# A change to a kernel

A Trainium2 kernel in Tile. Each change is traced through the code before it is run; then its result is given, and at the end why.

## The inputs

From the reference program:

~~~python
D_MODEL = 1024
BATCH = 1
SEQ = 256
DEPTH = 2
HEAD_DIM = 64
N_HEADS_MIX = 4
W_MIX = N_HEADS_MIX * HEAD_DIM
N_MIXERS = 4
QBLK = 128
ROPE_THETA = 500000.0
ROPE_DIMS = HEAD_DIM // 4
EPS = 1e-6
NEG = -1e30
BIG = 1e30
NSA_CMP_LEN = 32
NSA_CMP_STRIDE = 16
NSA_CMP_HIDDEN = 2 * HEAD_DIM
NSA_SEL_LEN = 64
NSA_TOPN = 16
NSA_WINDOW = 512
DIL_CONFIGS = ((128, 1), (512, 4), (2048, 16))
FOX_BIAS_INIT = 2.0
D_FF = 2816
N_EXPERTS = 8
TOP_K = 2
N_DENSE_LAYERS = (DEPTH + 1) // 2
N_MOE_LAYERS = DEPTH // 2
IN_SIZES = (W_MIX, 6 * HEAD_DIM, 3 * N_HEADS_MIX, 3 * W_MIX, 3 * W_MIX, 3 * W_MIX, N_HEADS_MIX, N_MIXERS * D_MODEL)
IN_COLS = sum(IN_SIZES)
POS_OFFSET_MAX = 4096
kernel_name = 'hybrid_nsa_dilated_stickbreak_fox_moe'
~~~

The reference program's inputs, by name, type and shape:

~~~text
x: float32 [1, 256, 1024]
c: float32 [1, 1024]
positions: int32 [1, 256]
w_ada: float32 [2, 1024, 6144]
b_ada: float32 [2, 6144]
norm_mix: float32 [2, 1024]
norm_ffn: float32 [2, 1024]
w_in: float32 [2, 1024, 7056]
qk_gain: float32 [2, 8, 64]
nsa_pe_k: float32 [2, 32, 64]
nsa_pe_v: float32 [2, 32, 64]
nsa_ck_w1: float32 [2, 2048, 128]
nsa_ck_w2: float32 [2, 128, 64]
nsa_cv_w1: float32 [2, 2048, 128]
nsa_cv_w2: float32 [2, 128, 64]
fox_bias: float32 [2, 4]
w_branch: float32 [2, 4, 256, 1024]
w_out: float32 [2, 1024, 1024]
ffn_w1: float32 [1, 1024, 2816]
ffn_w3: float32 [1, 1024, 2816]
ffn_w2: float32 [1, 2816, 1024]
router_w: float32 [1, 1024, 8]
moe_w1: float32 [1, 8, 1024, 2816]
moe_w3: float32 [1, 8, 1024, 2816]
moe_w2: float32 [1, 8, 2816, 1024]
~~~

## The kernel

This version passes the check below. Parts that the changes do not touch are left out, as marked.

~~~python
import math
from collections import deque
from contextlib import ExitStack
import numpy as np
import concourse.bass as bass
import concourse.tile as tile
from concourse import mybir
from concourse._compat import with_exitstack
F32 = mybir.dt.float32
F32R = mybir.dt.float32r
I32 = mybir.dt.int32
U32 = mybir.dt.uint32
AF = mybir.ActivationFunctionType
OP = mybir.AluOpType
AX = mybir.AxisListType
PSUM = bass.MemoryType.PSUM
P = 128
D = 1024
S = 256
L = 2
KD = D // P
NH = 4
DH = 64
FF = 2816
# ... lines 25 to 30 stand in the diff
ADA_MIX = (((0, 2), (0, 4), (0, 3)), ((1, 4), (1, 3)))
ADA_FFN = ((1, 1), (1, 0))
STEP_MIX = (14.0, 18.0)
# ... lines 34 to 76 left out
def _consts():
# ... lines 78 to 101 left out
    put("iota", np.arange(256)[None, :])
    put("sel", (i[:, None] % 32) == np.arange(32)[None, :])
    inv = np.float32(500000.0) ** (-np.arange(0, 16, 2, dtype=np.float32) / np.float32(16))
    put("inv", inv[None, :])
    put("iota8", np.arange(8)[None, :])
    return c
class Stream:
    def __init__(self, clk, plan):
        self.clk, self.plan = clk, plan
        self.free = deque()
        self.lanes = {}
        self.loaded = {}
        self.nload = 0
        self.index = {}
        self.pieces = []
# ... lines 117 to 123 stand in the diff
        self.done = {}
        self.wring = deque()
        self.look = -1
        self.limit = {}
        self.naux = 0
    def add_slots(self, pool, names, last=None):
        for n in names:
            self.limit[n] = len(self.plan) if last is None else self.index[last]
            self.free.append((pool, n))
# ... lines 133 to 139 stand in the diff
        return self.lanes.setdefault(name, (deque(), deque()))
    def request(self, key, ap, lane="aux"):
        self.lane(lane)[0].append((key, ap))
        self.issue()
    def move(self, lane, last=None):
        free = self.lane(lane)[1]
        while free:
            self.add_slots(free[0][0], [free.popleft()[1]], last)
    def _load(self, key, ap, name, slot, free):
        t = slot[0].tile([P, CH], F32, name=name, tag=slot[1])
# ... lines 150 to 153 left out
        if self.plan[-1][0] == key:
# ... lines 155 to 159 left out
    def issue(self):
# ... lines 161 to 165 left out
        while self.nload < len(self.plan):
# ... lines 167 to 172 left out
            key, ap = self.plan[self.nload]
            self._load(key, ap, f"raw{self.nload}", self.free.popleft(), self.free)
            self.nload += 1
    def _release(self, key):
        _, _, slot, free = self.loaded.pop(key)
        free.append(slot)
        self.issue()
    def ensure(self, upto):
        while self.nsplit < min(upto, len(self.pieces)):
            key, h = self.pieces[self.nsplit]
            if key not in self.loaded:
# ... lines 184 to 196 stand in the diff
            self.done[self.nsplit] = (wh[:, :hn], wl[:, :hn])
            if h == 1:
                self._release(key)
            self.nsplit += 1
    def presplit(self, key, n=2):
        self.ensure(self.at[(key, 0)] + n)
    def half(self, key, h):
        p = self.at[(key, h)]
        self.ensure(p + 1)
        return self.done.pop(p)
    def halves(self, key):
        p = self.at[(key, 0)]
        for h in range(2):
            self.ensure(p + h + 1 + self.look)
            yield self.done.pop(p + h)
# ... lines 212 to 217 left out
    def raw(self, key):
        t, n = self.loaded[key][:2]
        return t[:, :n]
    def raw_done(self, key):
        self._release(key)
class Clock:
# ... lines 224 to 228 left out
        self.bufs = {}
        self.last = 0.0
# ... lines 231 to 233 left out
    def box(ap):
# ... lines 235 to 237 left out
        lo = hi = ap.offset % row if row > 1 else 0
        for st, n in q[1:]:
# ... lines 240 to 244 left out
    def tile(self, ap):
        n = ap.name
        if n not in self.tiles:
            acc = {}
            t = ap.tensor
            tag = getattr(t, "tag", None)
            if tag is not None:
                h = self.bufs.setdefault(tag, [])
                k = t.tag_meta.bufs
                if len(h) >= k:
                    acc[(0, P, 0, 1 << 30, None, True)] = max(self.tiles[h[-k]].values(), default=0.0)
                h.append(n)
            self.tiles[n] = acc
        return self.tiles[n]
# ... lines 259 to 275 left out
    def note(self, eng, op, outs, ins, tiled):
# ... lines 277 to 283 left out
        if op == "dma_start":
            self.t[eng] = start + 0.05
            if eng == "sy":
                self.bus = max(self.bus, start + 1.3) + outs[0].nbytes() / 360e3
                end = self.bus + 1.9
            else:
                end = start + 4.0
        else:
            end = self.t[eng] = start + self.cost(eng, op, outs[0], ins, tiled)
# ... lines 293 to 298 left out
        self.last = max(self.last, end)
# ... lines 300 to 317 left out
                self.clk.note(self.name, op, o, i, "tile_position" in kw)
            return r
        return call
class Weave:
# ... lines 322 to 327 left out
    def add(self, gen, first=False):
        self.threads.insert(0 if first else len(self.threads), [gen, 0.0, None])
# ... lines 330 to 332 left out
    def _step(self, th, force=False):
        gen, ready, wait = th
        t = self.clk.t
        if wait is not None and wait != "sync":
# ... lines 337 to 348 left out
        th[2] = None
        self.clk.last = 0.0
# ... lines 351 to 355 left out
        th[1] = max(th[1], self.clk.last + 0.1)
# ... lines 357 to 380 left out
        self.back = set()
# ... lines 382 to 392 left out
        while self.tail in self.back:
# ... lines 394 to 396 left out
def trunk(ctx, tc, A):
    nc = tc.nc
    clk = Clock(nc)
    pe, dv, sc, gp, sy = clk.pe, clk.dv, clk.sc, clk.gp, clk.sy
    ctx.enter_context(tc.manual_schedule())
    cpool = ctx.enter_context(tc.tile_pool(name="cpool", bufs=1))
    rpool = ctx.enter_context(tc.tile_pool(name="rpool", bufs=1))
    wpool = ctx.enter_context(tc.tile_pool(name="wpool", bufs=1))
    sm = ctx.enter_context(tc.tile_pool(name="sm", bufs=2))
    mb = ctx.enter_context(tc.tile_pool(name="mixb", bufs=1))
    psx = ctx.enter_context(tc.tile_pool(name="psx", bufs=3, space=PSUM))
    psm = ctx.enter_context(tc.tile_pool(name="psm", bufs=2, space=PSUM))
    pst = ctx.enter_context(tc.tile_pool(name="pst", bufs=2, space=PSUM))
    psa = ctx.enter_context(tc.tile_pool(name="psa", bufs=1, space=PSUM))
    def bank(pool, name, tag):
        return pool.tile([P, 512], F32, name=name, tag=tag)
    px = lambda name: bank(psx, name, "x")
    pm = lambda name: bank(psm, name, "m")
    pt = lambda name: bank(pst, name, "t")
    wv = Weave(clk)
    wv.bank = (pt("t0").tensor.tag, 2)
    pa = lambda name: bank(psa, name, "a")
    def acc_banks(name):
        return [px(f"{name}{b}") for b in range(3)] + [pa(f"{name}3")]
    plan = []
    def ko(w):
        return w.rearrange("(k p) n -> p k n", p=P)
    def add(key, ap):
        plan.append((key, ap))
    def ada_ap(key):
        _, l, s, j = key
# ... lines 428 to 461 left out
    ffn_items = with_lag([(("w1", 0, j), ("w3", 0, j)) for j in range(NF)], [("w2", 0, j) for j in range(NF)])
    pairs = [(e, j) for e in range(NE) for j in range(NF)]
    moe_items = with_lag([(("e13", e, j, 0), ("e13", e, j, 1)) for e, j in pairs], [("e2", e, j) for e, j in pairs])
    order = []
    for l in range(L):
        order += [("in", l, j) for j in range(12)] + mixf[l] + [("wo", l, j) for j in range(4)]
        order += ffn_items if l == 0 else moe_items
# ... lines 469 to 475 stand in the diff
    xT = cpool.tile([P, KD, S], F32, name="xT")
    bada = cpool.tile([P, L, 48], F32, name="bada")
    nrm = cpool.tile([P, 2, L, KD], F32, name="nrm")
# ... lines 479 to 481 left out
    posi = kp.tile([P, 2], I32, name="posi")
# ... lines 483 to 491 left out
    bp = bc.enter_context(tc.tile_pool(name="begin", bufs=1))
# ... lines 493 to 496 left out
        for s_ in (1, 0):
# ... lines 498 to 510 left out
    ident = C("ident")
    idr = cpool.tile([P, P], F32R, name="idr")
    def rsqrt(y, t, a):
        dv.tensor_scalar(t.bitcast(I32), a.bitcast(I32), 1, None, op0=OP.logical_shift_right)
        dv.tensor_scalar(y.bitcast(I32), t.bitcast(I32), -1.0, float(0x5F3759DF), op0=OP.mult, op1=OP.add)
        for _ in range(3):
# ... lines 517 to 519 left out
    def mm3(out, ah, al, bh, bl, start, stop):
        pe.matmul(out, ah, bh, start=start, stop=False)
        pe.matmul(out, ah, bl, start=False, stop=False)
        pe.matmul(out, al, bh, start=False, stop=stop)
    cact = cpool.tile([P, KD], F32, name="cact")
    sc.activation(cact, cT, AF.Tanh, scale=0.5)
    dv.scalar_tensor_tensor(cact, cact, 1.0, cT, op0=OP.add, op1=OP.mult)
    dv.tensor_scalar(cact, cact, 0.5, None, op0=OP.mult)
# ... lines 528 to 542 left out
    for s_ in range(2):
# ... lines 544 to 551 left out
    def ada_cols(q, fill=lambda: warm(WARM[0])):
        ps = pa(f"ada0{q}")
# ... lines 554 to 564 left out
        ps = pt(f"adas{q}")
# ... lines 566 to 602 left out
    class Gap:
# ... lines 604 to 609 left out
        def fill(self, n=1):
            for _ in range(n):
                if self.j == 0:
                    self.ps = px(f"adag{self.l}{self.s}")
                key = ("ada", self.l, self.s, self.j)
                w = st.raw(key).rearrange("p (k n) -> p k n", k=2)
                for k in range(2):
                    ada_mm(self.ps[:, 0:256], w[:, k], 2 * self.j + k, self.j == 0 and k == 0, self.j == 3 and k == 1)
                st.raw_done(key)
                self.j += 1
        def end(self):
            yield "sync"
            while self.j < 4:
                yield self.fill()
                yield "sync"
            row = sm.tile([P, 512], F32, name=f"adarow{self.l}{self.s}", tag="sq", bufs=3)[:, 0:256]
            dv.tensor_copy(row, self.ps[:, 0:256])
            yield "sync"
            ada_mod(self.l, self.s, row)
    def rope_tables():
# ... lines 630 to 634 left out
        kk = bp.tile([P, 2, 8], F32, name="kk")
        big = 12582912.0
        dv.tensor_scalar(kk, ang, 1.0 / (2 * math.pi), big, op0=OP.mult, op1=OP.add)
        dv.tensor_scalar(kk, kk, -big, None, op0=OP.add)
        rest = 2 * math.pi
        for bits in (6, 15, 24, None):
            cpart = np.float32(rest if bits is None else math.floor(rest * 2 ** bits) / 2 ** bits)
            rest -= float(cpart)
            dv.scalar_tensor_tensor(ang, kk, -float(cpart), ang, op0=OP.mult, op1=OP.add)
        lim = 3.1415925
        r2 = bp.tile([P, 2, 8], F32, name="r2")
        dv.tensor_scalar(kk, ang, math.pi / 2, None, op0=OP.is_gt)
        dv.tensor_scalar(r2, ang, math.pi / 2, None, op0=OP.add)
        dv.scalar_tensor_tensor(r2, kk, -2 * math.pi, r2, op0=OP.mult, op1=OP.add)
        dv.tensor_scalar(ang, ang, lim, -lim, op0=OP.min, op1=OP.max)
# ... lines 650 to 657 stand in the diff
            self.sq = []
        def feed(self, dp):
            sq = sm.tile([P, 512], F32, name=f"sq{self.tag}{dp}", tag="sq", bufs=3)
            sc.activation(sq, xT[:, 2 * dp:2 * dp + 2, :].rearrange("p a t -> p (a t)"), AF.Square)
            if dp == 1:
                gp.tensor_tensor(self.sq[0], self.sq[0], sq, op=OP.add)
            else:
                self.sq.append(sq)
            if dp == 3:
                self.ps = pm(f"nps{self.tag}")
                for n, sq in enumerate(self.sq):
                    for a in range(2):
                        for i in range(2):
                            pe.matmul(self.ps[:, i:i + 1], sq[:, a * S + i * P:a * S + (i + 1) * P], C("ones", 0, 1),
                                      start=(n + a + i == 0), stop=(n + a + i == 4))
        def feed_all(self):
            sq = [sm.tile([P, 512], F32, name=f"sq{self.tag}{n}", tag="sq", bufs=3) for n in range(3)]
# ... lines 675 to 685 left out
        def stats(self, fill=lambda: None):
# ... lines 687 to 705 left out
        def tiles(self, ds, l, which, each=None):
# ... lines 707 to 713 left out
            def first(d):
                if d % 2 == 0:
                    self.u2 = sm.tile([P, 512], F32, name=f"u{self.tag}{d}", tag="sq", bufs=3)
# ... lines 717 to 734 left out
        def finish(self, l, which, each=None):
            self.tiles(range(KD), l, which, each)
    def feat_part(ps, w, h, ks):
        wh, wl = (v.rearrange("p (k n) -> p k n", k=4) for v in w)
        for k in ks:
            for t in range(2):
                kk = h * 4 + k
                mm3(ps[:, t * S:(t + 1) * S], wh[:, k, t * P:(t + 1) * P], wl[:, k, t * P:(t + 1) * P],
                    hh[:, kk, :], hl[:, kk, :], start=(kk == 0 and t == 0), stop=(kk == KD - 1 and t == 1))
    def tok_part(ps, w, h, ks, n=256):
        wh, wl = (v.rearrange("p (k n) -> p k n", k=4) for v in w)
        for i in range(2):
            for k in ks:
                kk = h * 4 + k
# ... lines 749 to 760 left out
    def acc_chunk(key, ps4, xh, xl, first, then=None, mid=None):
# ... lines 762 to 778 left out
    def mixer(l, mb, mp, pre):
# ... lines 780 to 789 left out
        merged = mb.tile([P, KD, S], F32, name="merged")
# ... lines 791 to 799 left out
        def evac_tok(ps, c0, n):
            v = ps.rearrange("p (i n) -> p i n", i=2)
            a, b = c0, c0 + n
            if a < NQK:
                e = min(b, NQK)
                sc.activation(qk[:, :, a:e], v[:, :, 0:e - a], AF.Copy)
                sq = mp.tile([P, 2, 256], F32, name="qsq", tag="t2k", bufs=2)
# ... lines 807 to 894 left out
                Pm = mp.tile([P, 1552], F32, name="P" + name, tag="Pm", bufs=2)
# ... lines 896 to 939 left out
            Pm = mp.tile([P, 1552], F32, name="P" + name, tag="Pm", bufs=2)
# ... lines 941 to 991 left out
        def pv(mi, name, parts, extra=None):
# ... lines 993 to 1014 left out
            oh = mb.tile([P, 512], F32R, name="oh" + name, tag="oh", bufs=2)
# ... lines 1016 to 1039 left out
        def compress_hidden(kv):
# ... lines 1041 to 1043 left out
            for r in range(4):
                for g in range(4):
                    j = 4 * r + g
                    pe.matmul(ps[32 * g:32 * (g + 1), 0:P], blk[:, j, :], w[:, j, :], start=(r == 0), stop=(r == 3),
                              tile_position=(0, 32 * g))
# ... lines 1049 to 1263 left out
        half = {}
# ... lines 1265 to 1290 left out
        for it in mixf[l]:
# ... lines 1292 to 1298 left out
            else:
                mi = it[2]
                wv.until(lambda: mi in oT)
                oh, ol, kt = oT.pop(mi)
# ... lines 1303 to 1337 left out
        mh = mb.tile([P, 512], F32R, name=f"mh{l}{j}", tag="oh", bufs=2)
        ml = mb.tile([P, 512], F32R, name=f"ml{l}{j}", tag="ol", bufs=2)
        mv = merged[:, 2 * j:2 * j + 2, :].rearrange("p a t -> p (a t)")
        sc.activation(mh, mv, AF.Copy, scale=0.5)
        dv.scalar_tensor_tensor(ml, mv, 0.5, mh.bitcast(F32), op0=OP.mult, op1=OP.subtract)
# ... lines 1343 to 1352 left out
    def ffn(fp, norm_next, gap):
        banks = acc_banks("f2")
        acts = {}
        wv.add(ada_thread(ADA_FFN, STEP_FFN), True)
        def up(j):
# ... lines 1358 to 1372 left out
        def down(j):
            ah, al = acts.pop(j)
            last = j == NF - 1
            if last:
                wv.until(lambda: not wv.threads)
            acc_chunk(("w2", 0, j), banks, [ah[:, 0:S], ah[:, S:512]], [al[:, 0:S], al[:, S:512]], j == 0,
                      residual(banks, mod[(0, 5)], norm_next, gap) if last else None)
        for j in range(NF):
            up(j)
            if j:
                down(j - 1)
        down(NF - 1)
    def moe(fp, nf, gap, consts):
        ohs = sm.tile([P, D], F32R, name="ohs", tag="adarow", bufs=1)
        ohv = ohs[:, 0:512].rearrange("p (a e s) -> p a e s", a=2, e=2)
        cste, rw = consts
        us, iota = cste[:, 0:P], cste[:, P:]
        rwh = fp.tile([P, KD, NE], F32R, name="rwh")
# ... lines 1391 to 1403 stand in the diff
        flips = {}
        def flip(d):
            for (i, n), ps in flips.items():
                pe.matmul(ps[:, d % 4 * P:(d % 4 + 1) * P], (hh, hl)[n][:, d, i * P:(i + 1) * P], idr, start=True,
                          stop=True)
        def flipped(b):
            for (i, n), ps in flips.items():
                sc.activation((th, tl)[n][:, i, b * 512:(b + 1) * 512], ps, AF.Copy)
        def each(d):
            if d == 0:
                for i, n, bank_ in ((0, 0, px), (0, 1, px), (1, 0, pa), (1, 1, pt)):
                    flips[(i, n)] = bank_(f"tt{i}{n}")
            mm3(rl[0:NE, 0:S], rwh[:, d, :], rwl[:, d, :], hh[:, d, :], hl[:, d, :], start=(d == 0), stop=(d == KD - 1))
            if d < 4:
                flip(d)
        nf.finish(1, 1, each)
        flipped(0)
        lgT = sm.tile([P, 512], F32, name="lgT", tag="sq", bufs=3)[0:NE, 0:S]
        dv.tensor_copy(lgT, rl[0:NE, 0:S])
        lg = pm("lg")
        for i in range(2):
# ... lines 1425 to 1430 stand in the diff
        i8 = fp.tile([P, 2, 8], U32, name="i8")
        f8 = fp.tile([P, 2, 8], F32, name="f8")
        for i in range(2):
# ... lines 1434 to 1437 left out
        m1 = fp.tile([P, 2, NE], F32, name="m1")
        m2 = fp.tile([P, 2, NE], F32, name="m2")
        msk = fp.tile([P, 2, NE], F32, name="msk")
        gat = fp.tile([P, 2, NE], F32, name="gat")
        pos = fp.tile([P, 2, NE], F32, name="pos")
        w = fp.tile([P, 2, 2], F32, name="gw")
        io = iota[:, S:S + NE][:, None, :].to_broadcast([P, 2, NE])
        for c, mk in enumerate((m1, m2)):
            dv.tensor_tensor(mk, io, f8[:, :, c:c + 1].to_broadcast([P, 2, NE]), op=OP.is_equal)
        dv.tensor_tensor(msk, m1, m2, op=OP.add)
        ps = pm("pos")
        pe.matmul(ps[:, 0:8], us, msk[:, 0], start=True, stop=True)
# ... lines 1450 to 1465 stand in the diff
            dv.reciprocal(w[:, :, 0:1], w[:, :, 0:1])
            dv.tensor_tensor(w[:, :, 1:2], w[:, :, 1:2], w[:, :, 0:1], op=OP.mult)
            for i in range(2):
                dv.tensor_scalar(m1[:, i], m1[:, i], w[:, i, 0:1], None, op0=OP.mult)
                dv.scalar_tensor_tensor(gat[:, i], m2[:, i], w[:, i, 1:2], m1[:, i], op0=OP.mult, op1=OP.add)
# ... lines 1471 to 1509 stand in the diff
                yh = mb.tile([P, 512], F32R, name=f"yh{tag}{n}", tag="oh", bufs=2)
                yl = mb.tile([P, 512], F32R, name=f"yl{tag}{n}", tag="ol", bufs=2)
                sc.activation(yh, banks[n], AF.Copy, scale=gs[:, 0:1])
# ... lines 1513 to 1527 stand in the diff
                            sc.activation(t2[:, t * S:(t + 1) * S], ps[:, t * S:(t + 1) * S], AF.Copy,
                                          scale=mod[(1, 5)][:, 2 * b + t:2 * b + t + 1])
                        o = xT[:, 2 * b:2 * b + 2, :].rearrange("p a t -> p (a t)")
                        dv.tensor_tensor(o, o, t2, op=OP.add)
                    else:
                        for t in range(2):
                            d = 2 * b + t
                            dv.scalar_tensor_tensor(xT[:, d, :], ps[:, t * S:(t + 1) * S], mod[(1, 5)][:, d:d + 1],
# ... lines 1536 to 1610 stand in the diff
            for e in range(NE):
# ... lines 1612 to 1618 stand in the diff
                for b in range(2):
                    ps = pt(f"gx{e}{b}")
                    for j in range(4):
                        d = b * 4 + j
                        for n, (src, i) in enumerate([(s_, i_) for s_ in (th, tl) for i_ in range(2)]):
                            pe.matmul(ps[:, j * P:(j + 1) * P], src[:, i, d * P:(d + 1) * P], ohv[:, i, e % 2],
                                      start=(n == 0), stop=(n == 3))
                    dv.tensor_copy(Xx[:, b * 4:(b + 1) * 4, :].rearrange("p a s -> p (a s)"), ps)
                yb = [px(f"xy{e}{n}") for n in range(2)]
                for j in range(NF):
                    ws = []
                    for c in range(2):
                        wt = rpool.tile([P, CH], F32, name=f"xw13{e}_{j}{c}", tag=f"r{c}")
                        sy.dma_start(wt, A["moe_w13"][0, e, j, c])
                        ws.append(wt.rearrange("p (k n) -> p k n", k=4))
                    w2t = fp.tile([P, CH], F32, name=f"xw2{e}_{j}", tag="f11")
                    sy.dma_start(w2t.rearrange("p (k n) -> p k n", k=2), ko(A["moe_w2"][0, e, j * 256:(j + 1) * 256]))
                    for t in range(2):
# ... lines 1637 to 1643 stand in the diff
                        a = s
                        sc.activation(s[:, 0:P], ps[:, 0:P], AF.Silu)
                        dv.tensor_tensor(s[:, 0:P], s[:, 0:P], ps[:, P:2 * P], op=OP.mult)
                        for n in range(2):
                            pe.matmul(yb[n], a[:, 0:P], w2t[:, t * 1024 + n * 512:t * 1024 + (n + 1) * 512],
                                      start=(j == 0 and t == 0), stop=(j == NF - 1 and t == 1))
                yy = scale_y(yb, gs, f"x{e}")
                for f in scatter_steps(yy, ohT, f"x{e}", True):
# ... lines 1652 to 1659 left out
        ps = {n: px(n) for n in ("pcq", "pck", "pt0")}
# ... lines 1661 to 1702 left out
    for l in range(L):
        nf = Norm(f"f{l}")
        with ExitStack() as mc:
            mp = mc.enter_context(tc.tile_pool(name=f"mix{l}", bufs=1, reuse_waits="tile"))
            merged, half = mixer(l, mb, mp, pre if l == 0 else {})
        if l == 1:
            kc.close()
        with ExitStack() as fc:
            fp = fc.enter_context(tc.tile_pool(name=f"ffn{l}", bufs=1, reuse_waits="tile"))
            last = ("w2", 0, NF - 1) if l == 0 else None
            st.add_slots(fp, [f"f{l}{i}" for i in range(NX[l])], last)
            st.add_halves(fp, [f"f{l}{i}" for i in range(NWX[l])], last)
            st.lane("gap")[1].extend((fp, f"g{l}{i}") for i in range(4))
            if l == 1:
                consts = [fp.tile([P, NCST - NCST2], F32, name="cste"), fp.tile([P, KD, NE], F32, name="rw")]
                sy.dma_start(consts[0], A["cst"][:, NCST2:])
                sy.dma_start(consts[1], A["router_w"])
            g1 = Gap(2 * l)
# ... lines 1721 to 1731 stand in the diff
                n2 = Norm("m1")
                g2 = Gap(1)
                g2.load()
                ffn(fp, n2, g2)
                dbg("dbg_ffn0")
                st.presplit(("in", 1, 0))
                n2.stats(lambda: g2.fill(FILL[1][1]))
                g2.fill(FILL[1][2])
                st.lane("gap")[1].clear()
                n2.finish(1, 0)
                wv.add(g2.end(), True)
            else:
                moe(fp, nf, g1, consts)
def host_arrays(inputs):
# ... lines 1746 to 1759 left out
    a["b_ada"] = np.ascontiguousarray(f["b_ada"].reshape(L, 48, P).transpose(2, 0, 1))
    a["norms"] = np.stack([f[n].reshape(L, KD, P).transpose(2, 0, 1) for n in ("norm_mix", "norm_ffn")], axis=1)
# ... lines 1762 to 1764 left out
    full = np.concatenate([w[:, :, :t0], w[:, :, nt:]], axis=2)
    a["w_in"] = cols(full, full.shape[2] // 256)
    tail = w[:, :, t0:nt].reshape(L, KD, P, nt - t0).transpose(0, 2, 1, 3)
    a["w_in_tail"] = np.ascontiguousarray(tail).reshape(L, P, KD * (nt - t0))
    a["qk_gain"] = f["qk_gain"]
    kv = lambda n: np.stack([f[n.format(c)] for c in "kv"], axis=1)
    a["nsa_pe"] = kv("nsa_pe_{}").reshape(L, 2, 16, 2, DH).transpose(3, 4, 0, 1, 2).reshape(P, L, 2, 16)
    a["nsa_w2"] = kv("nsa_c{}_w2").transpose(2, 0, 1, 3)
    for n in ("nsa_ck_w1", "nsa_cv_w1", "fox_bias", "w_branch", "w_out", "ffn_w2", "moe_w2"):
# ... lines 1774 to 1781 stand in the diff
def kernel(**inputs):
    import concourse.bacc as _bacc
    from concourse.bass_utils import run_bass_kernel_spmd as _run
# ... lines 1785 to 1790 left out
    aps["out"] = nc.dram_tensor("out_0", (P, KD, S), F32, kind="ExternalOutput").ap()
# ... lines 1792 to 1794 left out
    o = np.asarray(r.results[0]["out_0"])
    return np.ascontiguousarray(o.transpose(1, 0, 2).reshape(D, S).T).reshape(1, S, D)
~~~

## The check

Each version is built for the chip and then run in the instruction-level simulator with its race detector on. The run must end, and the outputs must be finite and agree with the reference within bounds. A version can fail by a data race, a semaphore race, a deadlock, NaN or inf, wrong values, a read of memory that it has not written, or a refusal by the build. The simulator fills memory that was never written with NaN and refuses most reads of bytes that still belong to an earlier tile. Tile gives a tile its slot at its first write; tiles of one tag take their slots in the order in which the code first writes them, while other ready work may be reordered; a deadlock over slots is found when the kernel is built.

## Change 1, to the kernel above

~~~diff
--- before.py
+++ after.py
@@ -25,6 +25,8 @@
 NF = FF // 256
 NE = 8
 SLOTS = 128
+BASE, MORE = 64, 32
+RAW = ("e13", "e2")
 NEG = -1e30
 EPS = 1e-6
 CH = 2048
@@ -117,7 +119,8 @@
         for ci, (key, ap) in enumerate(plan):
             assert key not in self.index, key
             self.index[key] = ci
-            self.pieces += [(key, 0), (key, 1)]
+            if key[0] not in RAW:
+                self.pieces += [(key, 0), (key, 1)]
         self.pieces[1:3] = self.pieces[2:0:-1]
         self.at = {p: i for i, p in enumerate(self.pieces)}
         self.nsplit = 0
@@ -133,7 +136,7 @@
         self.issue()
     def add_halves(self, pool, names, last=None):
         for n in names:
-            self.limit["wh" + n] = len(self.plan) if last is None else self.index[last]
+            self.limit["w" + n] = len(self.plan) if last is None else self.index[last]
             self.wring.appendleft((pool, n))
             self.look += 1
     def lane(self, name):
@@ -184,13 +187,13 @@
                 break
             t, n = self.loaded[key][:2]
             hn = n // 2
-            while self.limit["wh" + self.wring[0][1]] < self.index[key]:
+            while self.limit["w" + self.wring[0][1]] < self.index[key]:
                 self.wring.popleft()
                 self.look -= 1
             pool, tag = self.wring[0]
             self.wring.rotate(-1)
-            wh = pool.tile([P, CH // 2], F32R, name=f"wh{self.nsplit}", tag="wh" + tag)
-            wl = pool.tile([P, CH // 2], F32R, name=f"wl{self.nsplit}", tag="wl" + tag)
+            w = pool.tile([P, CH], F32R, name=f"w{self.nsplit}", tag="w" + tag)
+            wh, wl = w[:, :CH // 2], w[:, CH // 2:]
             src = t[:, h * hn:(h + 1) * hn]
             self.clk.sc.activation(wh[:, :hn], src, AF.Copy)
             self.clk.dv.tensor_tensor(wl[:, :hn], src, wh[:, :hn].bitcast(F32), op=OP.subtract)
@@ -469,7 +472,7 @@
     for it in order:
         add_item(it)
     st = Stream(clk, plan)
-    NSLOT, NWH, NWX, NX = 3, 4, (0, 0), (4, 5)
+    NSLOT, NWH, NWX, NX = 3, 4, (0, 0), (4, 4)
     st.add_halves(wpool, [str(i) for i in range(NWH)])
     cst = cpool.tile([P, NCST0], F32, name="cst")
     cT = cpool.tile([P, KD], F32, name="cT")
@@ -650,8 +653,8 @@
         dv.tensor_scalar(r2, r2, lim, -lim, op0=OP.min, op1=OP.max)
         sc.activation(sin, ang, AF.Sin)
         sc.activation(cos, r2, AF.Sin)
-    hh = cpool.tile([P, KD, S], F32R, name="hh")
-    hl = cpool.tile([P, KD, S], F32R, name="hl")
+    hh = cpool.tile([P, KD, S], F32R, name="hh", tag="hh")
+    hl = cpool.tile([P, KD, S], F32R, name="hl", tag="hl")
     class Norm:
         def __init__(self, tag):
             self.tag = tag
@@ -1391,13 +1394,12 @@
         rwl = fp.tile([P, KD, NE], F32R, name="rwl")
         sc.activation(rwh, rw, AF.Copy)
         dv.tensor_tensor(rwl, rw, rwh.bitcast(F32), op=OP.subtract)
-        xe = mb.tile([P, 2, KD, SLOTS], F32R, name="xe", tag="merged")
-        half = lambda e: 0 if e % 2 == 0 else 1 + e // 2 % 2
         def X(e):
-            if half(e) == 2:
-                return xe[:, 0], xe[:, 1]
-            c = slice(half(e) * SLOTS, (half(e) + 1) * SLOTS)
-            return hh[:, :, c], hl[:, :, c]
+            if e not in xs:
+                n = "hh" if e // 2 % 2 == 0 else "hl"
+                xs[e] = xs[e + 1] = cpool.tile([P, KD, S], F32, name=f"x{e}", tag=n)
+            return xs[e][:, :, e % 2 * SLOTS:(e % 2 + 1) * SLOTS]
+        xs = {}
         th = fp.tile([P, 2, D], F32R, name="th")
         tl = fp.tile([P, 2, D], F32R, name="tl")
         rl = pm("rl")
@@ -1425,6 +1427,8 @@
             pe.transpose(lg[:, i * 8:(i + 1) * 8], lgT[:, i * P:(i + 1) * P], C("ident", 0, NE)[0:NE, :])
         st.move("gap")
         st.move("aux")
+        st.add_slots(wpool, [f"w{i}" for i in range(NWH)])
+        st.add_slots(mb, ["merged"])
         for d in range(4, KD):
             flip(d)
         t8 = fp.tile([P, 2, 8], F32, name="t8")
@@ -1450,16 +1454,17 @@
         pe.matmul(ps[:, 8:16], C("ones"), msk[:, 0], start=True, stop=False)
         pe.matmul(ps[:, 8:16], us, msk[:, 1], start=False, stop=True)
         dv.tensor_scalar(pos, msk, -1000.0, 1000.0, op0=OP.mult, op1=OP.add)
-        st.presplit(("e13", 0, 0, 1), 2)
         flipped(1)
         dv.tensor_tensor(pos, pos, ps[:, 0:16].rearrange("p (i e) -> p i e", i=2), op=OP.add)
         cnt = fp.tile([P, 2], F32, name="cnt")
         cnti = fp.tile([P, 1], I32, name="cnti")
+        cnte = fp.tile([P, NE], I32, name="cnte")
         def gates():
             for i in range(2):
                 pe.matmul(ps[:, 16:24], C("ones"), msk[:, i], start=i == 0, stop=i == 1)
             dv.tensor_reduce(cnt[:, 0:1], ps[:, 16:24], axis=AX.X, op=OP.max)
             dv.tensor_copy(cnti, cnt[:, 0:1])
+            dv.tensor_copy(cnte, ps[:, 16:24])
             dv.tensor_tensor(w[:, :, 1:2], t8[:, :, 1:2], t8[:, :, 0:1], op=OP.subtract)
             sc.activation(w[:, :, 1:2], w[:, :, 1:2], AF.Exp)
             dv.tensor_scalar(w[:, :, 0:1], w[:, :, 1:2], 1.0, None, op0=OP.add)
@@ -1471,39 +1476,55 @@
         def onehot(e, off):
             dv.tensor_tensor(ohv, iota[:, off:off + SLOTS][:, None, None, :].to_broadcast([P, 2, 2, SLOTS]),
                              pos[:, :, e:e + 2][:, :, :, None].to_broadcast([P, 2, 2, SLOTS]), op=OP.is_equal)
-        def flip_oh(e, tag, res):
+        def columns(e, tag, lo, n):
+            o = fp.tile([P, 2, P], F32R, name=f"oc{tag}", tag="oc")
+            dv.tensor_tensor(o.rearrange("p i (c n) -> p i c n", n=n),
+                             iota[:, lo:lo + n][:, None, None, :].to_broadcast([P, 2, P // n, n]),
+                             pos[:, :, e:e + 1][:, :, :, None].to_broadcast([P, 2, P // n, n]), op=OP.is_equal)
+            return o
+        def flip_oh(e, tag, res, lo=0, n=BASE):
             def f():
+                oh = columns(e, f"{tag}{e}", lo, n)
                 ps = pt(f"rt{tag}{e}")
                 for i in range(2):
-                    pe.matmul(ps[:, i * P:(i + 1) * P], ohv[:, i, e % 2], idr, start=True, stop=True)
+                    pe.matmul(ps[:, i * P:(i + 1) * P], oh[:, i], idr, start=True, stop=True)
                 for i in range(2):
-                    pe.matmul(ps[:, S:S + 1], ohv[:, i, e % 2].bitcast(F32), gat[:, i, e:e + 1], start=(i == 0),
-                              stop=(i == 1))
-                ohT = ohs[:, 512 + e % 2 * S:512 + (e % 2 + 1) * S]
+                    pe.matmul(ps[:, S:S + 1], oh[:, i].bitcast(F32), gat[:, i, e:e + 1], start=(i == 0), stop=(i == 1))
+                ohT = ohs[:, 512:512 + S]
                 gs = fp.tile([P, 1], F32, name=f"gs{tag}{e}", tag="gs", bufs=2)
                 sc.activation(ohT, ps[:, 0:S], AF.Copy)
                 dv.tensor_copy(gs, ps[:, S:S + 1])
                 res["ohT"], res["gs"] = ohT, gs
             return f
+        def flip_more(e, res):
+            def f():
+                res["gso"] = fp.tile([P, 2], F32, name=f"gso{e}", tag="gso", bufs=2)
+                res["oho"] = fp.tile([P, 2, S], F32, name=f"oho{e}", tag="oho")
+                for r in range(2):
+                    oh = columns(e, f"o{r}{e}", BASE + r * MORE, MORE)
+                    ps = pt(f"ro{r}{e}")
+                    for i in range(2):
+                        pe.matmul(ps[:, i * P:(i + 1) * P], oh[:, i], idr, start=True, stop=True)
+                    for i in range(2):
+                        pe.matmul(ps[:, S:S + 1], oh[:, i].bitcast(F32), gat[:, i, e:e + 1], start=(i == 0),
+                                  stop=(i == 1))
+                    sc.activation(res["oho"][:, r], ps[:, 0:S], AF.Copy)
+                    dv.tensor_copy(res["gso"][:, r:r + 1], ps[:, S:S + 1])
+            return f
         def gather(e):
-            def pick(b, n):
+            def pick(b):
                 def f():
-                    first = e == 0
-                    ps = (px if first and n else pt)(f"g{e}{b}{n}")
+                    ps = pt(f"xg{e}{b}")
                     for t in range(2):
                         d = 2 * b + t
-                        for i in range(2):
-                            pe.matmul(ps[:, t * S:(t + 1) * S], (th, tl)[n][:, i, d * P:(d + 1) * P],
-                                      ohv[:, i].rearrange("p e s -> p (e s)"), start=(i == 0), stop=(i == 1))
+                        for n, (src, i) in enumerate([(s_, i_) for s_ in (th, tl) for i_ in range(2)]):
+                            pe.matmul(ps[:, t * S:(t + 1) * S], src[:, i, d * P:(d + 1) * P],
+                                      ohv[:, i].rearrange("p e s -> p (e s)"), start=(n == 0), stop=(n == 3))
                     v = ps.rearrange("p (t e s) -> p t e s", t=2, e=2)
-                    for k in range(2):
-                        o = X(e + k)[n][:, 2 * b:2 * b + 2, :]
-                        if first and n:
-                            dv.tensor_copy(o, v[:, :, k])
-                        else:
-                            sc.activation(o, v[:, :, k], AF.Copy)
+                    sc.activation(X(e)[:, 2 * b:2 * b + 2, :], v[:, :, 0], AF.Copy)
+                    dv.tensor_copy(X(e + 1)[:, 2 * b:2 * b + 2, :], v[:, :, 1])
                 return f
-            return [pick(b, n) for b in range(4) for n in range(2)]
+            return [pick(b) for b in range(4)]
         def scale_y(banks, gs, tag):
             out = []
             for n in range(2):
@@ -1513,15 +1534,23 @@
                 dv.scalar_tensor_tensor(yl, banks[n], gs[:, 0:1], yh.bitcast(F32), op0=OP.mult, op1=OP.subtract)
                 out.append((yh, yl))
             return out
-        def scatter_steps(yy, ohT, tag, final=None):
+        def scatter_steps(yy, ohT, tag, final=None, rest=None):
             def part(b):
                 def f():
                     ps = pt(f"sc{tag}{b}")
                     yh, yl = yy[b // 2]
                     for t in range(2):
                         o = ((2 * b + t) % 4) * P
-                        pe.matmul(ps[:, t * S:(t + 1) * S], yh[:, o:o + P], ohT, start=True, stop=False)
-                        pe.matmul(ps[:, t * S:(t + 1) * S], yl[:, o:o + P], ohT, start=False, stop=True)
+                        pe.matmul(ps[:, t * S:(t + 1) * S], yh[:, o:o + P], ohT, start=(t == 0), stop=False)
+                        pe.matmul(ps[:, t * S:(t + 1) * S], yl[:, o:o + P], ohT, start=False, stop=(t == 1))
+                    if rest is not None:
+                        reg, yo, oho = rest
+                        q = slice(MORE * b, MORE * (b + 1))
+                        def add(r):
+                            for t in range(2):
+                                pe.matmul(ps[:, t * S:(t + 1) * S], yo[q, r * S + t * P:r * S + (t + 1) * P],
+                                          oho[q, r, :], start=False, stop=(t == 1), tile_position=(MORE * b, 0))
+                        arms(reg, add)
                     if final is None:
                         t2 = sm.tile([P, 512], F32, name=f"sa{tag}{b}", tag="sq", bufs=3)
                         for t in range(2):
@@ -1536,75 +1565,152 @@
                                                     xT[:, d, :], op0=OP.mult, op1=OP.add)
                 return f
             return [part(b) for b in range(4)]
-        state = {0: {}, 1: {}}
+        def arms(reg, work):
+            with tc.If(reg > BASE):
+                work(0)
+                with tc.If(reg > BASE + MORE):
+                    work(1)
+        state = {0: {}}
         onehot(0, 0)
         for f in gather(0):
             f()
         gates()
-        side = deque([lambda: (gap.fill(4 - gap.j), st.move("gap")), flip_oh(0, "m", state[0]), lambda: deque(gap.end(), 0), flip_oh(1, "m", state[1])])
+        side = deque([lambda: (gap.fill(4 - gap.j), st.move("gap")), flip_oh(0, "m", state[0]),
+                      lambda: deque(gap.end(), 0), flip_more(0, state[0])])
         more = deque()
-        ybanks, acts, atT = {}, {}, {}
+        regs, ybanks, yobank, acts, atT, actso, atTo = {}, {}, {}, {}, {}, {}, {}
+        blocks = [tuple(range(j, min(j + 2, NF))) for j in range(0, NF, 2)]
+        def raw13(e, j, kk):
+            return st.raw(("e13", e, j, kk // 4)).rearrange("p (k t n) -> p k t n", k=4, t=2)[:, kk % 4]
+        def raw2(e, j):
+            return st.raw(("e2", e, j)).rearrange("p (t n) -> p t n", t=2)
         def up_half(e, j, c, ps):
-            Xh, Xl = X(e)
-            for h, (wh, wl) in enumerate(st.halves(("e13", e, j, c))):
-                whv = wh.rearrange("p (k n) -> p k n", k=2)
-                wlv = wl.rearrange("p (k n) -> p k n", k=2)
-                for k in range(2):
-                    kk = 4 * c + 2 * h + k
-                    mm3(ps, Xh[:, kk, :], Xl[:, kk, :], whv[:, k, :], wlv[:, k, :],
-                        start=(kk == 0), stop=(kk == KD - 1))
+            x = X(e)
+            for kk in range(4 * c, 4 * c + 4):
+                w = raw13(e, j, kk)
+                for t in range(2):
+                    pe.matmul(ps[t * BASE:(t + 1) * BASE, 0:S], x[:, kk, 0:BASE], w[:, t], start=(kk == 0),
+                              stop=(kk == KD - 1), tile_position=(0, t * BASE))
         def flip_act(e, j):
-            a = acts.pop((e, j))
             p2 = pt(f"at{e}_{j}")
-            for t in range(2):
-                pe.transpose(p2[:, t * P:(t + 1) * P], a[:, t * P:(t + 1) * P], ident)
-            at = sm.tile([P, 512], F32R, name=f"ath{e}_{j}", tag="sq", bufs=3)
-            ath, atl = at[:, 0:256], at[:, 256:512]
-            sc.activation(ath, p2[:, 0:256], AF.Copy)
-            dv.tensor_tensor(atl, p2[:, 0:256], ath.bitcast(F32), op=OP.subtract)
-            atT[(e, j)] = (ath, atl)
+            pe.transpose(p2[:, 0:P], acts.pop((e, j)), ident)
+            at = atT[(e, j)] = fp.tile([P, P], F32, name=f"at{e}_{j}", tag="at", bufs=2)
+            sc.activation(at, p2[:, 0:P], AF.Copy)
         def down(e, j):
             if j == 0:
                 ybanks[e] = [px(f"y{e}_{n}") for n in range(2)]
-            ath, atl = atT.pop((e, j))
-            for h, (wh, wl) in enumerate(st.halves(("e2", e, j))):
-                for n in range(2):
-                    mm3(ybanks[e][n], ath[:, h * P:(h + 1) * P], atl[:, h * P:(h + 1) * P],
-                        wh[:, n * 512:(n + 1) * 512], wl[:, n * 512:(n + 1) * 512],
-                        start=(j == 0 and h == 0), stop=(j == NF - 1 and h == 1))
+            at, w = atT.pop((e, j)), raw2(e, j)
+            for n in range(2):
+                for t in range(2):
+                    pe.matmul(ybanks[e][n][t * BASE:(t + 1) * BASE, :], at[:, t * BASE:(t + 1) * BASE],
+                              w[:, t, n * 512:(n + 1) * 512], start=(j == 0), stop=(j == NF - 1),
+                              tile_position=(0, t * BASE))
+        def up_more(e, b, ps):
+            x = X(e)
+            def work(r):
+                lo = BASE + r * MORE
+                for kk in range(KD):
+                    for p, j in enumerate(blocks[b]):
+                        w = raw13(e, j, kk)
+                        for t in range(2):
+                            g = MORE * (2 * p + t)
+                            pe.matmul(ps[g:g + MORE, r * S:(r + 1) * S], x[:, kk, lo:lo + MORE], w[:, t],
+                                      start=(kk == 0 and r == 0), stop=(kk == KD - 1), tile_position=(0, g))
+            return work
+        def down_more(e, b):
+            at = atTo.pop((e, b))
+            if b == 0:
+                yobank[e] = pa(f"yo{e}")
+            yo = yobank[e]
+            def work(r):
+                for p, j in enumerate(blocks[b]):
+                    w = raw2(e, j)
+                    for t in range(2):
+                        k = MORE * (2 * p + t)
+                        for q in range(4):
+                            pe.matmul(yo[MORE * q:MORE * (q + 1), r * S:(r + 1) * S], at[:, r, k:k + MORE],
+                                      w[:, t, q * S:(q + 1) * S], start=(b == 0 and k == 0 and r == 0),
+                                      stop=(b == len(blocks) - 1 and t == 1), tile_position=(0, MORE * q))
+            return work
+        def act_more(e, b, ps):
+            v = ps.rearrange("p (r n) -> p r n", r=2)
+            s = sm.tile([P, 512], F32, name=f"so{e}_{b}", tag="sq", bufs=3)[:, 0:S].rearrange("p (r n) -> p r n", r=2)
+            sc.activation(s, v[:, :, 0:P], AF.Silu)
+            dv.tensor_tensor(s, s, v[:, :, P:S], op=OP.mult)
+            actso[(e, b)] = s
+        def flip_more_act(e, b):
+            a = actso.pop((e, b))
+            p2 = pt(f"ao{e}_{b}")
+            for r in range(2):
+                pe.transpose(p2[:, r * P:(r + 1) * P], a[:, r], ident)
+            at = atTo[(e, b)] = fp.tile([P, 2, P], F32, name=f"ato{e}_{b}", tag="ato", bufs=2)
+            sc.activation(at, p2[:, 0:S].rearrange("p (r n) -> p r n", r=2), AF.Copy)
+        def done2(e, b):
+            for j in blocks[b]:
+                st.raw_done(("e2", e, j))
+        def finish(e):
+            yy = scale_y(ybanks.pop(e), state[e]["gs"], f"m{e}")
+            yo, src, gso = fp.tile([P, 512], F32, name=f"yo{e}", tag="yo"), yobank.pop(e), state[e]["gso"]
+            for r in range(2):
+                sc.activation(yo[:, r * S:(r + 1) * S], src[:, r * S:(r + 1) * S], AF.Copy, scale=gso[:, r:r + 1])
+            r = state.pop(e)
+            return scatter_steps(yy, r["ohT"], f"m{e}", e == NE - 1 or None, (regs[e], yo, r["oho"]))
         for i, (e, j) in enumerate(pairs):
+            if j == 0:
+                regs[e] = nc.values_load(cnte[0:1, e:e + 1], engines=(mybir.EngineType.PE,), min_val=0, max_val=S)
             if j == 0 and e % 2 and e + 1 < NE:
                 more.append(lambda e=e: onehot(e + 1, 0))
                 more.extend(gather(e + 1))
+            b, last = j // 2, j in (blocks[j // 2][-1],)
             ps = pm(f"uv{e}_{j}")
             up_half(e, j, 0, ps)
             if i:
                 flip_act(*pairs[i - 1])
+                if j % 2 == 0:
+                    flip_more_act(*((e, b - 1) if j else (e - 1, len(blocks) - 1)))
             up_half(e, j, 1, ps)
-            s = sm.tile([P, 512], F32, name=f"es{e}_{j}", tag="sq", bufs=3)[:, 0:256]
-            sc.activation(s, ps[:, 0:256], AF.Silu)
-            dv.tensor_tensor(s, s, ps[:, 256:512], op=OP.mult)
+            s = sm.tile([P, 512], F32, name=f"es{e}_{j}", tag="sq", bufs=3)[:, 0:P]
+            sc.activation(s, ps[:, 0:P], AF.Silu)
+            dv.tensor_tensor(s, s, ps[:, P:S], op=OP.mult)
             acts[(e, j)] = s
             if side:
                 side.popleft()()
+            if last:
+                pso = pm(f"uvo{e}_{b}")
+                ups = up_more(e, b, pso)
+                downs = down_more(e, b - 1) if b else None
+                def work(r):
+                    ups(r)
+                    if downs is not None:
+                        downs(r)
+                arms(regs[e], work)
+                act_more(e, b, pso)
+                for jj in blocks[b]:
+                    for c in range(2):
+                        st.raw_done(("e13", e, jj, c))
             if i:
                 e2, j2 = pairs[i - 1]
                 down(e2, j2)
+                if last and b:
+                    done2(e, b - 1)
                 if j2 == NF - 1:
-                    yy = scale_y(ybanks.pop(e2), state[e2]["gs"], f"m{e2}")
+                    arms(regs[e2], down_more(e2, len(blocks) - 1))
+                    done2(e2, len(blocks) - 1)
                     side.append(lambda: None)
-                    side.extend(scatter_steps(yy, state.pop(e2)["ohT"], f"m{e2}"))
-                    if e2 + 2 < NE:
-                        state[e2 + 2] = {}
-                        side.append(flip_oh(e2 + 2, "m", state[e2 + 2]))
+                    side.extend(finish(e2))
+                    state[e] = {}
+                    side.append(flip_oh(e, "m", state[e]))
+                    side.append(flip_more(e, state[e]))
             if more:
                 more.popleft()()
         e = NE - 1
         assert not side and not more
         flip_act(e, NF - 1)
+        flip_more_act(e, len(blocks) - 1)
         down(e, NF - 1)
-        yy = scale_y(ybanks.pop(e), state[e]["gs"], f"m{e}")
-        for f in scatter_steps(yy, state[e]["ohT"], f"m{e}", True):
+        arms(regs[e], down_more(e, len(blocks) - 1))
+        done2(e, len(blocks) - 1)
+        for f in finish(e):
             f()
         mxv = nc.values_load(cnti[0:1, 0:1], min_val=0, max_val=S)
         with tc.If(mxv > SLOTS):
@@ -1612,7 +1718,7 @@
                 if e % 2 == 0:
                     onehot(e, SLOTS)
                 r = {}
-                flip_oh(e, "x", r)()
+                flip_oh(e, "x", r, SLOTS, SLOTS)()
                 ohT, gs = r["ohT"], r["gs"]
                 Xx = fp.tile([P, CH], F32, name=f"Xx{e}", tag="f10")[:, 0:KD * SLOTS]
                 Xx = Xx.rearrange("p (k s) -> p k s", k=KD)
@@ -1637,7 +1743,7 @@
                         ps = pt(f"xu{e}_{j}{t}")
                         for wi in range(2):
                             for k in range(KD):
-                                o = wi * 256 + t * P
+                                o = t * 256 + wi * P
                                 pe.matmul(ps[:, wi * P:(wi + 1) * P], ws[k // 4][:, k % 4, o:o + P], Xx[:, k, :],
                                           start=(k == 0), stop=(k == KD - 1))
                         s = sm.tile([P, 512], F32, name=f"xs{e}_{j}{t}", tag="sq", bufs=3)
@@ -1721,11 +1827,10 @@
             g1.load()
             out_proj(l, merged, half, nf, g1)
             dbg(f"dbg_mix{l}")
-            st.presplit(("w1", 0, 0) if l == 0 else ("e13", 0, 0, 0))
+            if l == 0:
+                st.presplit(("w1", 0, 0))
             nf.stats(lambda: g1.fill(FILL[2 * l][1]))
             g1.fill(FILL[2 * l][2])
-            if l == 1:
-                st.presplit(("e13", 0, 0, 1), 1)
             if l == 0:
                 nf.finish(l, 1)
                 wv.add(g1.end(), True)
@@ -1774,8 +1879,8 @@
         a[n] = f[n]
     a["ffn_w1"] = cols(f["ffn_w1"], NF)
     a["ffn_w3"] = cols(f["ffn_w3"], NF)
-    up = np.stack([f[n].reshape(1, NE, 2, 4, P, NF, 256) for n in ("moe_w1", "moe_w3")], axis=6)
-    a["moe_w13"] = up.transpose(0, 1, 5, 2, 4, 3, 6, 7).reshape(1, NE, NF, 2, P, CH)
+    up = np.stack([f[n].reshape(1, NE, 2, 4, P, NF, 2, P) for n in ("moe_w1", "moe_w3")], axis=7)
+    a["moe_w13"] = up.transpose(0, 1, 5, 2, 4, 3, 6, 7, 8).reshape(1, NE, NF, 2, P, CH)
     a["router_w"] = np.ascontiguousarray(f["router_w"][0].reshape(KD, P, NE).transpose(1, 0, 2))
     a["cst"] = _consts()
     return {k: np.ascontiguousarray(v) for k, v in a.items()}
~~~

### Trace

1. The diff, in order.
- Constants `BASE, MORE = 64, 32` and `RAW`.
- `Stream`: `e13` and `e2` keys get no pieces. `wh` and `wl` become halves of one `[P, CH]` tile, tags `w0` to `w3`.
- `NX[1]` goes from 5 to 4: tag `f14` is dropped.
- `hh` and `hl` get explicit tags. `X(e)` takes F32 tiles under those tags; `xe` is removed.
- Raw slots `w0` to `w3` and `merged` join the stream. The `e13` presplit calls are removed.
- `cnte` holds the per-expert counts.
- `columns` (tag `oc`), `flip_oh` with 64 slots, `flip_more` (tags `gso`, `oho`).
- `gather` sums `th` and `tl` in one `pt` bank.
- `scatter_steps`: new start flags, extra matmuls under `arms`.
- `arms`: nested `tc.If` on 64 and 96.
- `up_half`, `flip_act`, `down`: fp32 operands, 64-column tiles, tag `at`.
- `up_more` (`pm`), `down_more` (`pa`), `act_more` (`sq`), `flip_more_act` (`ato`), `finish` (`yo`).
- Main loop and tail.
- The fallback's column offset and the host layout of `moe_w13`.

2. Stream slots. `st.raw(key)` needs the key loaded. At j=3 the loop holds four `e13` chunks (j=2, 3) and `e2` 0 and 1, and `down(e, 2)` needs `e2` 2: seven chunks. Slots number 3 (`NSLOT`) + 4 (`f10` to `f13`) + 4 (`w`) + 1 (`merged`) = 12, before `gap` and `aux`. `with_lag` is left out, so the exact look-ahead is not traced. Each slot is 2048 fp32 = 8192 B, the size of the `w` tile and of `merged` (8×256). The last pieces are `("wo", 1, j)`, consumed in `out_proj` before `moe`, so the `w` tags are free.

3. Tags `hh` and `hl`. The last reads of the old tiles are `flip(d)` for d=4..7, written before `gather(0)`. Experts 0, 1 take `hh`; 2, 3 take `hl` (gathered during e=1); 4, 5 take `hh` (gathered during e=3, after expert 1's last `up_more`); 6, 7 take `hl`. `pick(b)` for b=0..3 writes d=0..7 for both experts, and the five `more` items are popped at j=0..4. No slot waits on a later reader.

4. Gather bank. ScalarE reads `v[:, :, 0]` and VectorE reads `v[:, :, 1]` of one PSUM tile. Both accesses are to one tensor traced under Tile, which serializes two engines on the same bank. The t=1 `start` clears bits only after the t=0 group is complete.

5. Base path. The host layout is `(k, t, {w1,w3}, 128)`, so `w[:, t]` is 256 wide. `up_half` writes `ps[0:64, 0:256]` and `ps[64:128, 0:256]`, each with `start=(kk == 0)`. The Trainium skill, "PSUM — Partial Sum Buffer", states that a first matmul clears bits only on the quadrants it writes; quadrants 0-1 and 2-3 are disjoint. Silu reads `ps[:, 0:P]` and the product reads `ps[:, P:S]`, all written. After the transpose, `at[:, t*64:(t+1)*64]` pairs with `w[:, t]` of `e2`. `columns` with n=64 repeats the one-hot twice, so the scatter adds the two partial sums. The fallback's `o = t * 256 + wi * P` matches the layout.

6. `side` order. At j=0 of expert e the queue gets a no-op, four scatter parts, `flip_oh` and `flip_more`, popped at j=1..7. The single `ohT` region and the single `oho` slot are rewritten at j=6 and 7, after the scatter parts at j=2..5. `state[e]` is filled before `finish(e)`.

7. `sq` with 3 slots. At an odd j, `es`, a transient `sa`, then `so` are taken. The next trip's `flip_act` and `flip_more_act` read `es` and `so` before the next `es` is written. At j=10 the same holds through the j=0 branch `(e - 1, len(blocks) - 1)`. No cycle forms.

8. Who writes `pso`? `pso = pm(f"uvo{e}_{b}")` is written only by `ups(r)` inside `arms(regs[e], work)`. `act_more(e, b, pso)` stands outside the `If`. It reads `v[:, :, 0:P]` and `v[:, :, P:S]`: all 128 partitions, all 512 columns.
- Trip e=0, j=1, b=0: r=0 writes columns 0:256 only if the count exceeds 64. r=1 writes columns 256:512 only if the count exceeds 96.
- The counts sum to 256×2 = 512. Eight counts above 96 would need at least 776, so at least one expert skips r=1 on any input.
- Trip j=10, b=5: NF = 2816/256 = 11, so `blocks[5] = (10,)`. Only p=0 runs and g is 0 or 32, so partitions 0..63 are written at most. Partitions 64..127 are unwritten even with both arms taken.

Does any line fill the rest? No memset or unconditional matmul targets `pso`, and `start=True` clears bits, not data. The two `m` banks held `nps`, `rl`, `lg`, `pos` and `uv` tiles before. The Silu activation therefore reads bytes not written under `uvo`. This happens at e=0, j=1 if expert 0 has at most 96 tokens, and at e=0, j=10 at the latest if nothing refuses the run before.

9. `yobank`. It is written only under `arms`, and `finish` reads `src[:, r*S:(r+1)*S]` for r=0, 1 unconditionally. This is the same fault for any expert with at most 96 tokens, and it comes after the read in step 8. The start flag `b == 0 and k == 0 and r == 0` fires once per quadrant q. The r=1 columns then overwrite on cleared bits, since MATMULs complete in program order.

10. Scatter extras. `yo[q]` and `oho[q]` start at partition 32b, matching `tile_position=(MORE * b, 0)`. Each part has its own `pt` tile and uses one 32-row tile. The Trainium skill does not say how a full-array write followed by a 32-row write into one bank is treated; this point stays open and lies after step 8. `start=(t == 0)` keeps the bits of both halves set for the later accumulation.

11. Operands and registers. `cnte` is written in `gates()` before the first `values_load`. The new PSUM reads are on ScalarE or VectorE with one PSUM input each, and matmul operands pair F32 with F32 or F32R with F32R. The register is loaded for PE only, and the `If` bodies hold only matmuls. The printed lines do not show how the builder treats a tile whose first write lies inside an `If`.

12. Space in `ffn1`, per partition. Removed: 8192 B. Added: `oc` 1024, `oho` 2048, `at` 1024, `ato` 2048, `yo` 2048, which is 8192 B, plus the small `gso` and `cnte`. Growth is about a hundred bytes, and the total cannot be formed because other pools are left out.

13. Weighing. No build refusal follows from the printed lines; the conditional first write and the space total remain unproven risks. The read in `act_more` is certain on every schedule if expert 0 has at most 96 tokens, and it precedes the read in `finish`. The banks held earlier tiles, so a refused read is expected before any NaN reaches an output. The forecast is a read of PSUM not written under `uvo`.

Verdict before the run: it reads memory that it has not written, or goes out of bounds (chance of passing: 6 in 100).

### Result

The version read memory that it had not written, or went out of bounds.

~~~text
RuntimeError: Attempt to read data for psum tensor uvo0_0_8802 (id: 279) accessed memory that's potentially conflicting with
  - br33_8155 (line 415, id: 256)
  - uv0_0_8748 (line 415, id: 275)
~~~

## Why change 1 failed

Another version passed the same check. Against the failing version (the hunks that bear on the fault; 5 others are left out):

~~~diff
--- before.py
+++ after.py
@@ -1630,7 +1633,8 @@
                         for q in range(4):
                             pe.matmul(yo[MORE * q:MORE * (q + 1), r * S:(r + 1) * S], at[:, r, k:k + MORE],
                                       w[:, t, q * S:(q + 1) * S], start=(b == 0 and k == 0 and r == 0),
-                                      stop=(b == len(blocks) - 1 and t == 1), tile_position=(0, MORE * q))
+                                      stop=(b == len(blocks) - 1 and k == MORE and r == 0),
+                                      tile_position=(0, MORE * q))
             return work
         def act_more(e, b, ps):
             v = ps.rearrange("p (r n) -> p r n", r=2)
@@ -1662,6 +1666,12 @@
                 more.append(lambda e=e: onehot(e + 1, 0))
                 more.extend(gather(e + 1))
             b, last = j // 2, j in (blocks[j // 2][-1],)
+            if last:
+                pso = pm(f"uvo{e}_{b}")
+                dv.memset(pso, 0.0)
+            if j == 1:
+                yobank[e] = pa(f"yo{e}")
+                dv.memset(yobank[e], 0.0)
             ps = pm(f"uv{e}_{j}")
             up_half(e, j, 0, ps)
             if i:
@@ -1676,7 +1686,6 @@
             if side:
                 side.popleft()()
             if last:
-                pso = pm(f"uvo{e}_{b}")
                 ups = up_more(e, b, pso)
                 downs = down_more(e, b - 1) if b else None
                 def work(r):
~~~

The rule comes from the check's description, and the message shows it: the simulator refuses most reads of bytes that still belong to an earlier tile. `pso = pm(f"uvo{e}_{b}")` is written only by `ups(r)` inside `arms`, while `act_more` reads all 128 partitions and 512 columns outside any `If`. The tile named is `uvo0_0` (e=0, b=0, trip j=1). With both arms taken, g = 0, 32, 64, 96 and r = 0, 1 would cover the bank, so an arm was skipped: expert 0 has at most 96 tokens. With `bufs=2`, `uv0_0`, `uv0_1` and `uvo0_0` alternate, so `uvo0_0` takes the bank of `uv0_0`, which wrote columns 0:256. `br33` likely owns the remaining columns. The message names no reader; it is likely the Silu.

The repair adds `dv.memset(pso, 0.0)` and `dv.memset(yobank[e], 0.0)` outside the arms. This is a cure: skipped regions hold zeros, and the Trainium skill, "PSUM — Partial Sum Buffer", states that 0 is the seed safe under either bit state.

On a chip the read returns stale data, and that page says it stays readable. Consumers of a skipped half sit in arms that are also skipped, and the down matmuls of block 5 use only columns 0:64 of `at[:, r]`. The stale values still pass through the transposes in `flip_more_act`. No harm is shown (not run).

The trace in hindsight. Step 8 decided it: `pso` is written only under `arms` and read outside by `act_more`. Its counts hold: 8×97 = 776 exceeds 512, and `blocks[5] = (10,)` writes partitions 0..63. The message settles step 8's alternative: the read failed at e=0, j=1. It also settles steps 11 and 12, since the build accepted the conditional first write and the space. Step 9's second fault on `yobank` was never reached; the passing version zeroes that tile at `j == 1`. Step 10's open point on the 32-row write stays unsettled for the chip. Step 2 rested on left-out lines (`with_lag`, the `aux` slots), and step 12 on left-out pools.

To carry over. When a change moves the writes of a PSUM tile inside `tc.If` arms, check for each reader outside the arms who writes every partition and column it reads when an arm is skipped or the last block is short. A matmul's start flag clears bits, not data, so it fills nothing outside the matmul's own output.
